# A change to a kernel

A Trainium2 kernel in Tile for eight cores. Each change is traced through the code before it is run; then its result is given, and at the end why.

## The inputs

From the reference program:

~~~python
D_MODEL = 1024
BATCH = 1
SEQ = 1024
DEPTH = 1
D_MIX = D_MODEL
ROPE_THETA = 500000.0
Q_BLOCK = 128
NSA_HEADS = 8
NSA_KV_GROUPS = 2
NSA_HPG = NSA_HEADS // NSA_KV_GROUPS
NSA_HEAD_DIM = 64
NSA_ROPE_DIM = NSA_HEAD_DIM // 4
CMP_BLOCK = 32
CMP_STRIDE = 16
CMP_HIDDEN = 4 * NSA_HEAD_DIM
SLC_BLOCK = 64
SLC_TOPK = 16
WINDOW = 512
FORCE_SCORE = 1e9
MLA_HEADS = 8
MLA_NOPE_DIM = 64
MLA_ROPE_DIM = 32
MLA_V_DIM = 64
MLA_Q_RANK = 384
MLA_KV_RANK = 256
D_FF = 2816
ALPHA = (2.0 * DEPTH) ** 0.25
BETA = (8.0 * DEPTH) ** -0.25
N_MOD = 9
EPS = 1e-5
NSA_Q = NSA_HEADS * NSA_HEAD_DIM
NSA_KV = NSA_KV_GROUPS * NSA_HEAD_DIM
NSA_GATE = 3 * NSA_HEADS
IN_SIZES = [NSA_Q] + [NSA_KV] * 6 + [NSA_GATE, MLA_Q_RANK, MLA_KV_RANK, MLA_ROPE_DIM]
D_IN = sum(IN_SIZES)
kernel_name = "hymba_nsa_mla_macaron_deepnorm_adaln"
~~~

The reference program's inputs, by name, type and shape, before any split over the cores:

~~~text
x: bfloat16 [1, 1024, 1024]
c: bfloat16 [1, 1024]
w_ada: bfloat16 [1, 1024, 9216]
b_ada: bfloat16 [1, 9216]
ln_g: bfloat16 [1, 3, 1024]
ln_b: bfloat16 [1, 3, 1024]
ffn1_wg: bfloat16 [1, 1024, 2816]
ffn1_wu: bfloat16 [1, 1024, 2816]
ffn1_wd: bfloat16 [1, 2816, 1024]
w_in: bfloat16 [1, 1024, 1976]
cmp_k_pos: bfloat16 [1, 32, 64]
cmp_k_w1: bfloat16 [1, 2048, 256]
cmp_k_w2: bfloat16 [1, 256, 64]
cmp_v_pos: bfloat16 [1, 32, 64]
cmp_v_w1: bfloat16 [1, 2048, 256]
cmp_v_w2: bfloat16 [1, 256, 64]
mla_q_norm: bfloat16 [1, 384]
mla_kv_norm: bfloat16 [1, 256]
mla_w_uq: bfloat16 [1, 384, 768]
mla_w_ukv: bfloat16 [1, 256, 1024]
w_out: bfloat16 [1, 1024, 1024]
ffn2_wg: bfloat16 [1, 1024, 2816]
ffn2_wu: bfloat16 [1, 1024, 2816]
ffn2_wd: bfloat16 [1, 2816, 1024]
~~~

## The kernel

This version passes the check below. Lines that stand in the diff are not repeated here, as marked.

~~~python
import contextlib
import ml_dtypes
import numpy as np
import concourse.bass as bass
from concourse import mybir
AX = ("core_a", "core_b", "hbm")
BF, F16, F32 = mybir.dt.bfloat16, mybir.dt.float16, mybir.dt.float32
AF, OP = mybir.ActivationFunctionType, mybir.AluOpType
AXX = mybir.AxisListType.X
ALPHA = 2.0 ** 0.25
EPS = 1e-5
NEG = -1e30
# ... lines 13 to 19 stand in the diff
        inv = (np.float32(500000.0) ** (-np.arange(half, dtype=np.float32) / np.float32(half))).astype(np.float32)
        ang = pos * inv[None, :]
        return np.cos(ang).astype(np.float32), np.sin(ang).astype(np.float32)
    c8, s8 = cs(8)
    c16, s16 = cs(16)
    rope = np.concatenate([c8, c8, -s8, s8, c16, c16, -s16, s16], 1).astype(np.float32)
    a = np.arange(128)
    q, k = a[:, None], a[None, :]
    mq = np.where(k > q, NEG, 0.0)
    wq = np.where(k <= q, NEG, 0.0)
    n = np.arange(64)
# ... lines 31 to 41 stand in the diff
    nc = tc.nc
    PE, ACT, DVE, POOL, SP = nc.tensor, nc.scalar, nc.vector, nc.gpsimd, nc.sync
    out = outs[0]
    rope_np, cbf_np, cmt_np, idf_np, oh_np, kc1_np = tables()
    rope_d = nc.inline_tensor(rope_np, name="rope_d")
    cbf_d = nc.inline_tensor(cbf_np, name="cbf_d")
    cmt_d = nc.inline_tensor(cmt_np, name="cmt_d")
    idf_d = nc.inline_tensor(idf_np, name="idf_d")
    oh_d = nc.inline_tensor(oh_np, name="oh_d")
    kc1_d = nc.inline_tensor(kc1_np, name="kc1_d")
    pid = nc.sync.partition_id()
# ... lines 53 to 59 stand in the diff
            s.insert(axis, n)
            return ap.unsqueeze(axis).to_broadcast(s)
        def allgather(dst, src, pat):
            with tc.collective(replica_groups=G8, shared_outs=[dst], sems=1) as cc:
                (s,) = cc.sems
                inc = cc.remote_dma_broadcast_einops(dst, src, remote_sem=s, repeat=pat)
                cc.wait_inc(s, inc, acquire=[dst])
        def alltoall(dst, src):
            with tc.collective(replica_groups=G8, shared_outs=[dst], sems=1) as cc:
                (s,) = cc.sems
                inc = cc.remote_dma_broadcast_einops(dst, src, remote_sem=s, rearrange="R p S f -> S p R f")
# ... lines 71 to 77 stand in the diff
        csl = P.tile([128, 1], BF, name="csl")
        ctmp = P.tile([128, 1], F32, name="ctmp")
        rows = P.tile([128, 128], BF, name="rows")
        posr = P.tile([32, 128], BF, name="posr")
        cst = P.tile([128, 128], F32, name="cst")
        posT = P.tile([128, 32], BF, name="posT")
        ones = P.tile([128, 128], BF, name="ones")
        expo = P.tile([128, 128], F32, name="expo")
# ... lines 86 to 125 stand in the diff
        lg = [cst[:, 72 + 8 * i:80 + 8 * i] for i in range(3)]
        lb = [cst[:, 96 + 8 * i:104 + 8 * i] for i in range(3)]
        wi = ins["w_in"][0].rearrange("(k p) f -> p k f", p=128)
        def load_late_weights(wout):
            SP.dma_start(out=wuq[:], in_=ins["mla_w_uq"][0].rearrange("(k p) f -> p k f", p=128))
            SP.dma_start(out=wukv[:], in_=ins["mla_w_ukv"][0].rearrange("(k p) f -> p k f", p=128))
            for kind, nm in ((0, "k"), (1, "v")):
                for h in range(2):
# ... lines 134 to 157 stand in the diff
                for wi_, ws in ((0, gs), (1, us)):
                    for m in range(2):
                        for k in range(8):
                            PE.matmul(gu[:, wi_, m], ws[f][:, k, 128 * m:128 * m + 128], uT[:, k], start=k == 0, stop=k == 7)
                th = TMP.tile([128, 2, 128], F32, name="th")
                ACT.activation(th[:], gu[:, 0], AF.Tanh, scale=0.5)
                tg = TMP.tile([128, 2, 128], F32, name="tg")
                DVE.scalar_tensor_tensor(tg[:], th[:], 1.0, gu[:, 0], OP.add, OP.mult)
                DVE.tensor_tensor(hT[:, 2 * f:2 * f + 2], tg[:], gu[:, 1], OP.mult)
            y = ps.tile([128, 8, 128], F32, name="y", tag="y", bufs=1)
            for t in range(22):
                for k in range(8):
# ... lines 170 to 208 stand in the diff
            msend = P.tile([128, b - a], F32, name="msend%d" % part)
            mrecv = P.tile([128, 8, b - a], F32, name="mrecv%d" % part)
            DVE.tensor_copy(msend[:], pm[:, a:b])
# ... lines 212 to 219 stand in the diff
        DVE.tensor_scalar(der[:, 3], ga[2], 1.0, 0.25, OP.add, OP.mult)
        for l in range(2):
            a2, b2, ag, ab = (der[:, 4 + 4 * l + i] for i in range(4))
            DVE.scalar_tensor_tensor(a2, sc[l + 1], 1.0, lg[l], OP.add, OP.mult)
            DVE.scalar_tensor_tensor(b2, sc[l + 1], 1.0, lb[l], OP.add, OP.mult)
# ... lines 225 to 243 stand in the diff
        for k in range(8):
            SP.dma_start(out=win[:, k], in_=wi[:, k])
        load_late_weights(None)
        POOL.memset(send1[64:128, :, 0:384], 0.0)
        POOL.memset(send1[:, :, 576:578], 1.0)
        POOL.memset(send1[:, :, 642:643], 1.0)
        POOL.memset(send1[:, :, 646:648], 0.0)
        SP.dma_start(out=send1[64:67, :, 128:384], in_=oh_d[:, :, :])
# ... lines 252 to 260 stand in the diff
        for n in range(4):
            a, b = 512 * n, min(512 * n + 512, 1976)
            for k in range(8):
                PE.matmul(hp[:, a:b], uT[:, k], win[:, k, a:b], start=k == 0, stop=k == 7)
        hs = WP.tile([128, 20, 64], F16, name="hs")
        ACT.copy(hs[:].rearrange("p b d -> p (b d)"), hp[:, 0:1280])
        hv = hp[:, 0:1280].rearrange("p (b d) -> p b d", d=64)
        ra = WP.tile([128, 18, 16], F32, name="ra")
        rb = WP.tile([128, 18, 16], F32, name="rb")
        DVE.tensor_tensor(ra[:], hv[:, 0:18, 0:16], bc(rp[:, 0:16], 1, 18), OP.mult)
        DVE.tensor_tensor(rb[:, :, 0:8], hv[:, 0:18, 8:16], bc(rp[:, 16:24], 1, 18), OP.mult)
        DVE.tensor_tensor(rb[:, :, 8:16], hv[:, 0:18, 0:8], bc(rp[:, 24:32], 1, 18), OP.mult)
        DVE.tensor_tensor(hs[:, 0:10, 0:16], ra[:, 0:10], rb[:, 0:10], OP.add)
# ... lines 274 to 281 stand in the diff
        ACT.activation(scr[:, 0:256], hp[:, 1688:1944], AF.Square, accum_out=ssq[:, 1:2])
        DVE.tensor_scalar(ssq[:, 0:1], ssq[:, 0:1], 1.0 / 384, EPS, OP.mult, OP.add)
        DVE.tensor_scalar(ssq[:, 1:2], ssq[:, 1:2], 1.0 / 256, EPS, OP.mult, OP.add)
        POOL.tensor_tensor(ssq[:], ssq[:], expo[:, 0:2], OP.pow)
        cqn = WP.tile([128, 640], F16, name="cqn")
        DVE.tensor_scalar(cqn[:, 0:384], hp[:, 1304:1688], ssq[:, 0:1], None, OP.mult)
        DVE.tensor_scalar(cqn[:, 384:640], hp[:, 1688:1944], ssq[:, 1:2], None, OP.mult)
        tq = ps.tile([64, 8, 128], F16, name="tq", tag="t", bufs=2)
        for h in range(8):
            PE.transpose(tq[:, h], hs[:, h], idf[:])
        ACT.mul(send1[0:64, :, 0:128], tq[:], 0.125)
        tk = ps.tile([128, 6, 128], F16, name="tk", tag="t", bufs=2)
        for g in range(2):
            PE.transpose(tk[0:64, g], hs[:, 12 + g], idf[:])
            PE.transpose(tk[0:64, 2 + g], hs[:, 16 + g], idf[:])
            PE.transpose(tk[0:64, 4 + g], hs[:, 8 + g], idf[:])
            PE.transpose(tk[64:128, 4 + g], hs[:, 10 + g], idf[:])
        for g in range(2):
            r = slice(4 * g, 4 * g + 4)
            DVE.tensor_copy(send1[0:64, r, 128:256], bc(tk[0:64, g], 1, 4))
            ACT.copy(send1[0:64, r, 256:384], bc(tk[0:64, 2 + g], 1, 4))
            DVE.tensor_copy(send1[:, r, 384:512], bc(tk[:, 4 + g], 1, 4))
            POOL.tensor_copy(send1[:, r, 512:576], bc(hs[:, 14 + g], 1, 4))
            POOL.tensor_copy(send1[:, r, 578:642], bc(hs[:, 18 + g], 1, 4))
        alltoall(recv1[:], send1[:])
        tcq = ps.tile([128, 5, 128], F16, name="tcq", tag="t", bufs=2)
        for k in range(5):
            PE.transpose(tcq[:, k], cqn[:, 128 * k:128 * k + 128], idf[:])
        cqT = WP.tile([128, 5, 128], F16, name="cqT")
        for k in range(5):
            DVE.tensor_scalar(cqT[:, k], tcq[:, k], cst[:, 120 + k:121 + k], None, OP.mult)
        qp = ps.tile([128, 2, 512], F32, name="qp", tag="mm")
        for n in range(2):
            for k in range(3):
                PE.matmul(qp[:, n, 0:384], cqT[:, k], wuq[:, k, 384 * n:384 * n + 384], start=k == 0, stop=k == 2)
        qm = WP.tile([128, 8, 96], F16, name="qm")
        km = WP.tile([128, 8, 96], F16, name="km")
        mra = WP.tile([128, 9, 32], F32, name="mra")
        mrb = WP.tile([128, 9, 32], F32, name="mrb")
        for n in range(2):
            h4 = slice(4 * n, 4 * n + 4)
            qv = qp[:, n, 0:384].rearrange("p (h d) -> p h d", d=96)
            ACT.copy(qm[:, h4, 0:64], qv[:, :, 0:64])
            DVE.tensor_tensor(mra[:, h4], qv[:, :, 64:96], bc(rp[:, 32:64], 1, 4), OP.mult)
            DVE.tensor_tensor(mrb[:, h4, 0:16], qv[:, :, 80:96], bc(rp[:, 64:80], 1, 4), OP.mult)
            DVE.tensor_tensor(mrb[:, h4, 16:32], qv[:, :, 64:80], bc(rp[:, 80:96], 1, 4), OP.mult)
        DVE.tensor_tensor(mra[:, 8], hp[:, 1944:1976], rp[:, 32:64], OP.mult)
        DVE.tensor_tensor(mrb[:, 8, 0:16], hp[:, 1960:1976], rp[:, 64:80], OP.mult)
        DVE.tensor_tensor(mrb[:, 8, 16:32], hp[:, 1944:1960], rp[:, 80:96], OP.mult)
        DVE.tensor_tensor(qm[:, :, 64:96], mra[:, 0:8], mrb[:, 0:8], OP.add)
        DVE.tensor_tensor(km[:, :, 64:96], bc(mra[:, 8], 1, 8), bc(mrb[:, 8], 1, 8), OP.add)
        kv = ps.tile([128, 2, 512], F32, name="kv", tag="mm")
        for n in range(2):
            for k in range(2):
                PE.matmul(kv[:, n], cqT[:, 3 + k], wukv[:, k, 512 * n:512 * n + 512], start=k == 0, stop=k == 1)
        kvv = kv[:].rearrange("p n (h d) -> p (n h) d", d=128)
        ACT.copy(km[:, :, 0:64], kvv[:, :, 0:64])
        DVE.tensor_copy(send2[:, :, 256:320], kvv[:, :, 64:128])
        t1 = ps.tile([96, 8, 128], F16, name="t1", tag="t", bufs=2)
        for h in range(8):
            PE.transpose(t1[:, h], qm[:, h], idf[:])
        ACT.mul(send2[0:96, :, 0:128], t1[:], 96.0 ** -0.5)
        t2 = ps.tile([96, 8, 128], F16, name="t2", tag="t", bufs=2)
        for h in range(8):
            PE.transpose(t2[:, h], km[:, h], idf[:])
        DVE.tensor_copy(send2[0:96, :, 128:256], t2[:])
# ... lines 348 to 354 stand in the diff
        AP_ = A.__enter__()
        wout = AP_.tile([128, 8, 1024], BF, name="wout")
        for hf in range(2):
            SP.dma_start(out=wout[64 * hf:64 * hf + 64], in_=ins["w_out"][0, 512 * hf:512 * hf + 512, :].rearrange("(r p) f -> p r f", p=64))
        def sbank():
# ... lines 360 to 399 stand in the diff
        ngmm = AP_.tile([128, 8], F16, name="ngmm")
        o16 = AP_.tile([128, 8, 128], F16, name="o16")
        def segs(a, b, base):
            r = []
            while a < b:
                e = min(b, a + 4 - (a - base) % 4)
                r.append((a, e))
                a = e
            return r
        def smax(q, k, i, j0, edge, dst):
            s = sbank()
            for a, b in segs(j0, i + 1, j0):
                has_d, has_e = b == i + 1, edge and a == j0
                o = 128 * (a - j0)
                PE.matmul(s[:, o:o + 128 * (b - a)], q(i), k(a, b), start=True, stop=not (has_d or has_e))
                if has_e:
                    PE.matmul(s[:, 0:128], idb, wq, start=False, stop=not has_d)
                if has_d:
                    od = 128 * (i - j0)
                    PE.matmul(s[:, od:od + 128], idb, mq, start=False, stop=True)
            DVE.tensor_reduce(dst, s[:, 0:128 * (i + 1 - j0)], AXX, OP.max)
        def expT(qa, ka, j, j1, edge):
            s = sbank()
            for a, b in segs(j, j1, 0):
                has_d, has_e = a == j, edge and b == j1
                PE.matmul(s[:, 128 * a:128 * b], ka(j), qa(a, b), start=True, stop=not (has_d or has_e))
                if has_d:
                    PE.matmul(s[:, 128 * j:128 * j + 128], idb, mqt, start=False, stop=not has_e)
                if has_e:
                    PE.matmul(s[:, 128 * (j1 - 1):128 * j1], idb, wqt, start=False, stop=True)
            pt = AP_.tile([128, 1024], F16, name="pt", tag="pt", bufs=12)
            ACT.activation(pt[:, 128 * j:128 * j1], s[:, 128 * j:128 * j1], AF.Exp)
            return pt
        def finish(o, gate):
            ov = o[:, :, 0:260].rearrange("p b (i d) -> p b i d", d=65)
            r = AP_.tile([128, 8], F32, name="rr", bufs=2)
            rv = r[:].rearrange("p (b i) -> p b i", b=2)
            DVE.tensor_scalar(rv, ov[:, :, :, 64], 1e-30, None, OP.max)
            DVE.reciprocal(r[:], r[:])
            if gate is not None:
                DVE.tensor_tensor(r[:], r[:], gate, OP.mult)
            return ov, r
        def scaled(dst, ov, r):
            for b in range(2):
# ... lines 444 to 466 stand in the diff
        for i in range(8):
            PE.matmul(pm[64:67, 128 * i:128 * i + 128], ngm[:, i], idf[:], start=True, stop=True)
        DVE.tensor_copy(recv1[64:67, :, 0:128], pm[64:67, :].rearrange("p (i t) -> p i t", t=128))
        for i in range(8):
            smax(q2, k2, i, 0, False, mxm[:, i:i + 1])
        DVE.tensor_scalar(ngmm[:], mxm[:], -1.0, 60000.0, OP.mult, OP.min)
        pm2 = sbank()
        for i in range(8):
            PE.matmul(pm2[96:97, 128 * i:128 * i + 128], ngmm[:, i:i + 1], idf[:], start=True, stop=True)
        DVE.tensor_copy(recv2[96:97, :, 0:128], pm2[96:97, :].rearrange("p (i t) -> p i t", t=128))
        oacc = AP_.tile([128, 8, 64], F32, name="oacc")
        otmp = AP_.tile([128, 8, 64], F32, name="otmp")
        gate = lambda b: recv1[:, :, 643 + b]
        def branch(qa, ka, v, w):
            pts = [expT(qa, ka, j, min(8, j + w), w == 5 and j + 4 < 8) for j in range(8)]
            o = otile()
            for i in range(8):
                js = range(max(0, i - w + 1), i + 1)
                for j in js:
                    PE.matmul(o[:, i // 4, 65 * (i % 4):65 * (i % 4) + 65], pts[j][:, 128 * i:128 * i + 128], v(j), start=j == js[0], stop=j == i)
            return o
        o = branch(q1a, ksa, lambda j: recv1[:, j, 512:577], 8)
        ov, r = finish(o, gate(1))
        scaled(oacc, ov, r)
        o = branch(q1a, kwa, lambda j: recv1[:, j, 578:643], 5)
        ov, r = finish(o, gate(2))
        scaled(otmp, ov, r)
# ... lines 494 to 506 stand in the diff
        DVE.tensor_tensor(o16[:, :, 0:64], oacc[:], otmp2[:], OP.add)
        o = branch(q2a, k2a, lambda j: recv2[:, j, 256:321], 8)
        ov, r = finish(o, None)
        scaled(o16[:, :, 64:128], ov, r)
        to = ps.tile([128, 8, 128], F16, name="to", tag="o", bufs=1)
        for i in range(8):
            PE.transpose(to[:, i], o16[:, i], idf[:])
        ACT.copy(sendo[:], to[:])
        alltoall(recvo[:], sendo[:])
        pc.__exit__(None, None, None)
        pd = tc.psum_pool(name="pd", bufs=1, reuse_waits="tile")
        ps = pd.__enter__()
        y2 = ps.tile([128, 8, 128], F32, name="y2", tag="y", bufs=1)
        for k in range(8):
# ... lines 521 to 528 stand in the diff
            DVE.tensor_scalar(xo[:, k], zt[:, k], lg[2][:, k:k + 1], lb[2][:, k:k + 1], OP.mult, OP.add)
        tx = ps.tile([128, 8, 128], BF, name="tx", tag="t", bufs=2)
        for k in range(8):
            PE.transpose(tx[:, k], xo[:, k], idb)
        xs = P.tile([128, 1024], BF, name="xs")
        ACT.copy(xs[:].rearrange("p (k f) -> p k f", k=8), tx[:])
        A.__exit__(None, None, None)
        L = tc.sbuf_pool(name="L", bufs=1, reuse_waits="tile")
        LP = L.__enter__()
        xall = LP.tile([128, 8, 1024], BF, name="xall")
        allgather(xall[:], xs[:], "R p f -> S p R f")
# ... lines 540 to 542 stand in the diff
~~~

## The check

Each version is built for the chip and then run in the instruction-level simulator with its race detector on. The run must end, and the outputs must be finite and agree with the reference within bounds. A version can fail by a data race, a semaphore race, a deadlock, NaN or inf, wrong values, a read of memory that it has not written, or a refusal by the build. The simulator fills memory that was never written with NaN and refuses most reads of bytes that still belong to an earlier tile. Tile gives a tile its slot at its first write; tiles of one tag take their slots in the order in which the code first writes them, while other ready work may be reordered; a deadlock over slots is found when the kernel is built. The race detector takes semaphore waits and drains, with what follows from them, as order. Queue order serves between TensorE's matmuls and transposes, except in the row-tile case below; on another engine it does not order a compute instruction's write after an earlier compute instruction's read, whatever the distance. It also counts as data races, when nothing orders them, two engines on one PSUM bank and 32-partition quadrant, reads included; two matmuls from different row tiles of one tiling mode into one bank and quadrant; and two Pool instructions in which different Q7 cores both read or both write the same 16 partitions, the cores being counted from each operand's start partition. A wait on an engine's compute instruction covers its earlier compute instructions. Most reads of SBUF or PSUM bytes last written under another tensor's name are refused, padding included.

## Change 1, to the kernel above

~~~diff
--- before.py
+++ after.py
@@ -13,7 +13,8 @@
 G8 = [list(range(8))]
 F1, F2 = 648, 322
 def input_shard_spec():
-    return {"x": (None, AX, None), "c": (None, AX), "w_ada": (None, AX, None)}
+    return {"c": (None, AX), "w_ada": (None, AX, None), "ffn1_wg": (None, None, AX), "ffn1_wu": (None, None, AX),
+            "ffn1_wd": (None, AX, None)}
 def tables():
     pos = np.arange(1024, dtype=np.float32)[:, None]
     def cs(half):
@@ -31,11 +32,12 @@
     cm = np.concatenate([np.where((16 * n[None, :] + 31 > 128 * i + q) | (n[None, :] == 63), NEG, 0.0) for i in range(8)], 1)
     cbf = np.concatenate([np.eye(128), mq, mq.T, wq, wq.T, cm], 1).astype(ml_dtypes.bfloat16)
     t = np.arange(1024)
-    cmt = np.where(16 * n[:, None] + 31 > t[None, :], NEG, 0.0).astype(ml_dtypes.bfloat16)
+    n2 = np.arange(128)[:, None]
+    cmt = np.where((16 * n2 + 31 > t[None, :]) | (n2 >= 63), NEG, 0.0).astype(ml_dtypes.bfloat16)
     oh = np.zeros((3, 8, 256), np.float16)
     oh[0, :, 0:128] = 1
     oh[1, :, 128:256] = 1
-    kc1 = np.zeros((3, 64), np.float16)
+    kc1 = np.zeros((3, 128), np.float16)
     kc1[2] = 1
     return rope, cbf, cmt, np.eye(128, dtype=np.float16), oh, kc1
 def kernel(tc, ins, outs):
@@ -53,7 +55,6 @@
     es = contextlib.ExitStack()
     with es:
         P = es.enter_context(tc.sbuf_pool(name="P", bufs=1))
-        FW = es.enter_context(tc.sbuf_pool(name="FW", bufs=1))
         TMP = es.enter_context(tc.sbuf_pool(name="TMP", bufs=2))
         def bc(ap, axis, n):
             s = list(ap.shape)
@@ -71,7 +72,7 @@
                 cc.wait_inc(s, inc, acquire=[dst])
         idf = P.tile([128, 128], F16, name="idf")
         cbf = P.tile([128, 640 + 512], BF, name="cbf")
-        cmt = P.tile([64, 1024], BF, name="cmt")
+        cmt = P.tile([128, 1024], BF, name="cmt")
         rp = P.tile([128, 96], F32, name="rp")
         xin = P.tile([128, 1024], BF, name="xin")
         cin = P.tile([128, 1], BF, name="cin")
@@ -86,40 +87,28 @@
         idb = cbf[:, 0:128]
         mq, mqt, wq, wqt = (cbf[:, 128 * i:128 * (i + 1)] for i in range(1, 5))
         cmq = cbf[:, 640:1152].rearrange("p (i n) -> p i n", n=64)
+        xown = ins["x"][0, bass.ds(pid * 128, 128), :]
         SP.dma_start(out=cin[:], in_=ins["c"][0, :].unsqueeze(1))
-        SP.dma_start(out=xin[:], in_=ins["x"][0])
-        SP.dma_start(out=cbf[:], in_=cbf_d[:, :])
-        SP.dma_start(out=idf[:], in_=idf_d[:, :])
-        SP.dma_start(out=rows[0:72, :], in_=ins["b_ada"][0].rearrange("(j p) -> j p", p=128))
-        SP.dma_start(out=rows[72:96, :], in_=ins["ln_g"][0].rearrange("l (k p) -> (l k) p", p=128))
-        SP.dma_start(out=rows[96:120, :], in_=ins["ln_b"][0].rearrange("l (k p) -> (l k) p", p=128))
-        SP.dma_start(out=rows[120:123, :], in_=ins["mla_q_norm"][0].rearrange("(k p) -> k p", p=128))
-        SP.dma_start(out=rows[123:125, :], in_=ins["mla_kv_norm"][0].rearrange("(k p) -> k p", p=128))
-        SP.dma_start(out=posr[:, 0:64], in_=ins["cmp_k_pos"][0])
-        SP.dma_start(out=posr[:, 64:128], in_=ins["cmp_v_pos"][0])
-        SP.dma_start(out=rp[:], in_=rope_d[bass.ds(pid * 128, 128), :])
-        SP.dma_start(out=cmt[:], in_=cmt_d[:, :])
+        ACT.dma_start(out=idb, in_=cbf_d[:, 0:128])
+        ACT.dma_start(out=rows[0:72, :], in_=ins["b_ada"][0].rearrange("(j p) -> j p", p=128))
+        ACT.dma_start(out=rows[72:96, :], in_=ins["ln_g"][0].rearrange("l (k p) -> (l k) p", p=128))
+        ACT.dma_start(out=rows[96:120, :], in_=ins["ln_b"][0].rearrange("l (k p) -> (l k) p", p=128))
+        ACT.dma_start(out=rows[120:123, :], in_=ins["mla_q_norm"][0].rearrange("(k p) -> k p", p=128))
+        ACT.dma_start(out=rows[123:125, :], in_=ins["mla_kv_norm"][0].rearrange("(k p) -> k p", p=128))
         DVE.memset(ones[:], 2.0 ** -10)
         DVE.memset(expo[:], -0.5)
         mod = P.tile([128, 72], F32, name="mod")
         der = P.tile([128, 14, 8], F32, name="der")
-        xT = P.tile([128, 8, 128], BF, name="xT")
         xa = P.tile([128, 8, 128], F32, name="xa")
         uT = P.tile([128, 8, 128], F16, name="uT")
-        zt = P.tile([128, 8, 128], F32, name="zt")
-        zz = P.tile([128, 8, 2, 128], BF, name="zz")
-        st = P.tile([128, 2, 128], F32, name="st")
-        hT = P.tile([128, 22, 128], F16, name="hT")
+        zt = P.tile([128, 8, 128], F16, name="zt")
+        zz = P.tile([128, 8, 128], BF, name="zz")
         wuq = P.tile([128, 3, 768], BF, name="wuq")
         wukv = P.tile([128, 2, 1024], BF, name="wukv")
         w1 = P.tile([128, 32, 256], BF, name="w1")
         w2 = P.tile([128, 2, 2, 64], BF, name="w2")
         send1 = P.tile([128, 8, F1], F16, name="send1")
-        recv1 = P.tile([128, 8, F1], F16, name="recv1")
         send2 = P.tile([128, 8, F2], F16, name="send2")
-        recv2 = P.tile([128, 8, F2], F16, name="recv2")
-        sendo = P.tile([128, 8, 128], F16, name="sendo")
-        recvo = P.tile([128, 8, 128], F16, name="recvo")
         sh = [mod[:, 24 * i:24 * i + 8] for i in range(3)]
         sc = [mod[:, 24 * i + 8:24 * i + 16] for i in range(3)]
         ga = [mod[:, 24 * i + 16:24 * i + 24] for i in range(3)]
@@ -134,24 +123,24 @@
                     SP.dma_start(out=w1[64 * kind:64 * kind + 64, 16 * h:16 * h + 16, :],
                                  in_=ins["cmp_%s_w1" % nm][0].rearrange("(l d) f -> d l f", d=64)[:, 16 * h:16 * h + 16, :])
                 SP.dma_start(out=w2[:, kind], in_=ins["cmp_%s_w2" % nm][0].rearrange("(m p) f -> p m f", p=128))
-        def ffn_weights(pre):
+        def ffn_weights(pre, FW):
             wg = ins[pre + "_wg"][0].rearrange("(k p) f -> p k f", p=128)
             wu = ins[pre + "_wu"][0].rearrange("(k p) f -> p k f", p=128)
             wd = ins[pre + "_wd"][0].rearrange("(t p) f -> p t f", p=128)
             gs, us, ds = [], [], []
             for f in range(11):
-                g = FW.tile([128, 8, 256], BF, name="wgt", tag="wg", bufs=4)
-                u = FW.tile([128, 8, 256], BF, name="wut", tag="wu", bufs=4)
+                g = FW.tile([128, 8, 256], BF, name="wgt", tag="wg", bufs=6)
+                u = FW.tile([128, 8, 256], BF, name="wut", tag="wu", bufs=6)
                 SP.dma_start(out=g[:], in_=wg[:, :, 256 * f:256 * f + 256])
                 SP.dma_start(out=u[:], in_=wu[:, :, 256 * f:256 * f + 256])
                 gs.append(g)
                 us.append(u)
             for t in range(11):
-                d = FW.tile([128, 2, 1024], BF, name="wdt", tag="wd", bufs=4)
+                d = FW.tile([128, 2, 1024], BF, name="wdt", tag="wd", bufs=3)
                 SP.dma_start(out=d[:], in_=wd[:, 2 * t:2 * t + 2, :])
                 ds.append(d)
             return gs, us, ds
-        def ffn(w, ps):
+        def ffn(w, ps, hT):
             gs, us, ds = w
             for f in range(11):
                 gu = ps.tile([128, 2, 2, 128], F32, name="gu", tag="gu", bufs=3)
@@ -170,39 +159,63 @@
                     PE.matmul(y[:, k], ds[t // 2][:, t % 2, 128 * k:128 * k + 128], hT[:, t], start=t == 0 and k % 4 == 0, stop=t == 21 and k % 4 == 3)
             return y
         def ln(y, gate, ps):
+            s = ps.tile([128, 2, 128], F32, name="s", tag="t", bufs=2)
             for k in range(8):
                 DVE.scalar_tensor_tensor(zt[:, k], y[:, k], gate[:, k:k + 1], xa[:, k], OP.mult, OP.add)
-            s = ps.tile([128, 2, 128], F32, name="s", tag="t", bufs=2)
-            ACT.copy(zz[:, :, 0], zt[:])
-            ACT.activation(zz[:, :, 1], zt[:], AF.Square)
+                if k % 2:
+                    ACT.activation(zz[:, k - 1:k + 1], zt[:, k - 1:k + 1], AF.Square)
             for k in range(8):
-                PE.matmul(s[:], ones[:], zz[:, k], start=k == 0, stop=k == 7)
-            ACT.copy(st[:], s[:])
+                PE.matmul(s[:, 0], ones[:], zt[:, k], start=k == 0, stop=k == 7)
+            for k in range(8):
+                PE.matmul(s[:, 1], ones[:], zz[:, k], start=k == 0, stop=k == 7)
             msq = TMP.tile([128, 128], F32, name="msq")
-            DVE.tensor_tensor(msq[:], st[:, 0], st[:, 0], OP.mult)
-            DVE.scalar_tensor_tensor(msq[:], st[:, 1], EPS, msq[:], OP.add, OP.subtract)
-            rs = TMP.tile([128, 128], F32, name="rs")
-            POOL.tensor_tensor(rs[:], msq[:], expo[:], OP.pow)
-            DVE.tensor_tensor(zt[:], zt[:], bc(st[:, 0], 1, 8), OP.subtract)
+            rs = TMP.tile([128, 128], F16, name="rs")
+            ACT.activation(msq[:], s[:, 0], AF.Square)
+            DVE.scalar_tensor_tensor(msq[:], s[:, 1], EPS, msq[:], OP.add, OP.subtract)
+            ACT.activation(msq[:], msq[:], AF.Ln)
+            ACT.activation(rs[:], msq[:], AF.Exp, scale=-0.5)
+            DVE.tensor_tensor(zt[:], zt[:], bc(s[:, 0], 1, 8), OP.subtract)
             DVE.tensor_tensor(zt[:], zt[:], bc(rs[:], 1, 8), OP.mult)
         pa = tc.psum_pool(name="pa", bufs=1)
         ps = pa.__enter__()
+        Fp = tc.sbuf_pool(name="F", bufs=1, side="right")
+        F = Fp.__enter__()
         early = tc.sbuf_pool(name="early", bufs=1)
         E = early.__enter__()
         wad = E.tile([128, 9216], BF, name="wad")
-        for a, b in ((0, 2048), (2048, 5632), (5632, 9216)):
+        wg1 = F.tile([128, 8, 352], BF, name="wg1")
+        wu1 = F.tile([128, 8, 352], BF, name="wu1")
+        wd1 = F.tile([128, 3, 1024], BF, name="wd1")
+        uF = F.tile([128, 8, 1024], F16, name="uF")
+        hF = F.tile([128, 3, 1024], F16, name="hF")
+        xv = ins["x"][0].rearrange("(t p) f -> p t f", p=128)
+        SP.dma_start(out=wad[:, 0:2048], in_=ins["w_ada"][0, :, 0:2048])
+        xps = []
+        for c in range(4):
+            xp_ = F.tile([128, 8, 256], BF, name="xp_", tag="xp", bufs=4)
+            SP.dma_start(out=xp_[:], in_=xv[:, :, 256 * c:256 * c + 256])
+            xps.append(xp_)
+        SP.dma_start(out=wg1[:], in_=ins["ffn1_wg"][0].rearrange("(k p) f -> p k f", p=128))
+        SP.dma_start(out=wu1[:], in_=ins["ffn1_wu"][0].rearrange("(k p) f -> p k f", p=128))
+        for a in (2048, 4400, 6800):
+            b = {2048: 4400, 4400: 6800, 6800: 9216}[a]
             SP.dma_start(out=wad[:, a:b], in_=ins["w_ada"][0, :, a:b])
-        w1f = ffn_weights("ffn1")
+        SP.dma_start(out=wd1[:, 0:2], in_=ins["ffn1_wd"][0, 0:256, :].rearrange("(t p) f -> p t f", p=128))
+        SP.dma_start(out=wd1[0:96, 2], in_=ins["ffn1_wd"][0, 256:352, :])
+        SP.dma_start(out=xin[:], in_=xown)
+        SP.dma_start(out=idf[:], in_=idf_d[:, :])
+        SP.dma_start(out=cbf[:, 128:1152], in_=cbf_d[:, 128:1152])
+        SP.dma_start(out=posr[:, 0:64], in_=ins["cmp_k_pos"][0])
+        SP.dma_start(out=posr[:, 64:128], in_=ins["cmp_v_pos"][0])
+        SP.dma_start(out=rp[:], in_=rope_d[bass.ds(pid * 128, 128), :])
+        SP.dma_start(out=cmt[:], in_=cmt_d[:, :])
         ACT.activation(ctmp[:], cin[:], AF.Tanh, scale=0.5)
         DVE.tensor_scalar(ctmp[:], ctmp[:], 0.5, 0.5, OP.mult, OP.add)
         DVE.tensor_tensor(csl[:], ctmp[:], cin[:], OP.mult)
         tr = ps.tile([128, 128], BF, name="tr", tag="t", bufs=2)
         PE.transpose(tr[:, 0:125], rows[0:125, :], idb[0:125, 0:125])
         DVE.tensor_copy(cst[:, 0:125], tr[:, 0:125])
-        tr2 = ps.tile([128, 128], BF, name="tr2", tag="t", bufs=2)
-        PE.transpose(tr2[:, 0:32], posr[:], idb[0:32, 0:32])
-        DVE.tensor_copy(posT[:], tr2[:, 0:32])
-        for part, (a, b) in enumerate(((0, 16), (16, 72))):
+        def mod_part(part, a, b):
             pm = ps.tile([128, 72], F32, name="pm", tag="t", bufs=2)
             for j in range(a, b):
                 PE.matmul(pm[:, j:j + 1], wad[:, 128 * j:128 * j + 128], csl[:], start=True, stop=True)
@@ -212,8 +225,43 @@
             allgather(mrecv[:], msend[:], "R p f -> S p R f")
             DVE.tensor_reduce(mod[:, a:b], mrecv[:].rearrange("p r f -> p f r"), AXX, OP.add)
             DVE.tensor_tensor(mod[:, a:b], mod[:, a:b], cst[:, a:b], OP.add)
-            if part == 0:
-                DVE.tensor_scalar(der[:, 0], sc[0], 1.0, None, OP.add)
+        mod_part(0, 0, 16)
+        DVE.tensor_scalar(der[:, 0], sc[0], 1.0, None, OP.add)
+        for k in range(8):
+            xp = ps.tile([128, 1024], BF, name="xp", tag="t", bufs=2)
+            for t in range(8):
+                PE.transpose(xp[:, 128 * t:128 * t + 128], xps[k // 2][:, t, 128 * (k % 2):128 * (k % 2) + 128], idb)
+            if k % 2:
+                DVE.tensor_scalar(uF[:, k], xp[:], der[:, 0, k:k + 1], sh[0][:, k:k + 1], OP.mult, OP.add)
+            else:
+                ACT.activation(uF[:, k], xp[:], AF.Identity, scale=der[:, 0, k:k + 1], bias=sh[0][:, k:k + 1])
+        MR = (128, 128, 96)
+        def gu_mm(gu, n, m, ks):
+            r = MR[m]
+            for k in ks:
+                for wi_, ws in ((0, wg1), (1, wu1)):
+                    PE.matmul(gu[0:r, wi_], ws[:, k, 128 * m:128 * m + r], uF[:, k, 512 * n:512 * n + 512], start=k == 0, stop=k == 7)
+        def gu_act(gu, n, m):
+            r = MR[m]
+            th = TMP.tile([128, 512], F16, name="th1")
+            ACT.activation(th[0:r], gu[0:r, 0], AF.Tanh, scale=0.5)
+            tg = TMP.tile([128, 512], F16, name="tg1")
+            DVE.scalar_tensor_tensor(tg[0:r], th[0:r], 1.0, gu[0:r, 0], OP.add, OP.mult)
+            DVE.tensor_tensor(hF[0:r, m, 512 * n:512 * n + 512], tg[0:r], gu[0:r, 1], OP.mult)
+        def gu_tile():
+            return ps.tile([128, 2, 512], F32, name="gu1", tag="gu", bufs=3)
+        gus = [gu_tile() for _ in range(3)]
+        for k in range(6):
+            for m in range(3):
+                gu_mm(gus[m], 0, m, (k,))
+        for m in range(3):
+            gu_mm(gus[m], 0, m, (6, 7))
+            gu_act(gus[m], 0, m)
+        for m in range(3):
+            g = gu_tile()
+            gu_mm(g, 1, m, range(8))
+            gu_act(g, 1, m)
+        mod_part(1, 16, 72)
         early.__exit__(None, None, None)
         DVE.tensor_scalar(der[:, 1], ga[0], 1.0, 0.25, OP.add, OP.mult)
         DVE.tensor_scalar(der[:, 2], ga[1], 1.0, None, OP.add)
@@ -225,19 +273,6 @@
             DVE.tensor_tensor(b2, b2, sh[l + 1], OP.add)
             DVE.tensor_scalar(ag, lg[l], ALPHA, None, OP.mult)
             DVE.tensor_scalar(ab, lb[l], ALPHA, None, OP.mult)
-        xp = ps.tile([128, 8, 128], BF, name="xp", tag="t", bufs=2)
-        for k in range(8):
-            PE.transpose(xp[:, k], xin[:, 128 * k:128 * k + 128], idb)
-        DVE.tensor_copy(xT[:], xp[:])
-        ACT.mul(xa[:], xT[:], ALPHA)
-        for k in range(8):
-            DVE.tensor_scalar(uT[:, k], xT[:, k], der[:, 0, k:k + 1], sh[0][:, k:k + 1], OP.mult, OP.add)
-        def post_ln(l):
-            a2, b2, ag, ab = (der[:, 4 + 4 * l + i] for i in range(4))
-            for k in range(8):
-                DVE.tensor_scalar(uT[:, k], zt[:, k], a2[:, k:k + 1], b2[:, k:k + 1], OP.mult, OP.add)
-                ACT.activation(xa[:, k], zt[:, k], AF.Identity, scale=ag[:, k:k + 1], bias=ab[:, k:k + 1])
-        y1 = ffn(w1f, ps)
         W = tc.sbuf_pool(name="W", bufs=1, reuse_waits="tile")
         WP = W.__enter__()
         win = WP.tile([128, 8, 1976], BF, name="win")
@@ -252,9 +287,57 @@
         POOL.memset(send2[96:128, :, 0:256], 0.0)
         POOL.memset(send2[96:97, :, 128:256], 1.0)
         POOL.memset(send2[:, :, 320:322], 1.0)
+        xo_ = ps.tile([128, 8, 128], BF, name="xo_", tag="t", bufs=2)
+        for k in range(8):
+            PE.transpose(xo_[:, k], xin[:, 128 * k:128 * k + 128], idb)
+        ACT.mul(xa[:], xo_[:], ALPHA)
+        tr2 = ps.tile([128, 128], BF, name="tr2", tag="t", bufs=2)
+        PE.transpose(tr2[:, 0:32], posr[:], idb[0:32, 0:32])
+        DVE.tensor_copy(posT[:], tr2[:, 0:32])
+        ACT.preload_act_table_set("natural_log_exp_and_others")
+        def post_ln(l):
+            a2, b2, ag, ab = (der[:, 4 + 4 * l + i] for i in range(4))
+            for k in range(8):
+                if k % 2:
+                    DVE.tensor_scalar(uT[:, k], zt[:, k], a2[:, k:k + 1], b2[:, k:k + 1], OP.mult, OP.add)
+                else:
+                    ACT.activation(uT[:, k], zt[:, k], AF.Identity, scale=a2[:, k:k + 1], bias=b2[:, k:k + 1])
+            for k in range(8):
+                POOL.tensor_scalar(xa[:, k], zt[:, k], ag[:, k:k + 1], ab[:, k:k + 1], OP.mult, OP.add)
+        yss = [F.tile([128, 8, 2, 128], F16, name="ys", tag="xp", bufs=4) for p in range(4)]
+        yrs = [F.tile([128, 8, 256], F16, name="yr%d" % p) for p in range(4)]
+        with tc.collective(replica_groups=G8, shared_outs=[t[:] for t in yrs], sems=4) as cc:
+            for p in range(4):
+                for n in range(2):
+                    yt = gu_tile()
+                    for c in range(2):
+                        k = 2 * p + c
+                        for t in range(3):
+                            r = MR[t]
+                            PE.matmul(yt[:, c], wd1[0:r, t, 128 * k:128 * k + 128], hF[0:r, t, 512 * n:512 * n + 512], start=t == 0, stop=t == 2)
+                    dst = yss[p][:, 4 * n:4 * n + 4].rearrange("p s c t -> p c s t")
+                    src = yt[:].rearrange("p c (s t) -> p c s t", t=128)
+                    if n:
+                        DVE.tensor_copy(dst, src)
+                    else:
+                        ACT.copy(dst, src)
+                inc = cc.remote_dma_broadcast_einops(yrs[p][:], yss[p][:].rearrange("p s c t -> p s (c t)"), remote_sem=cc.sems[p], rearrange="R p S f -> S p R f")
+                cc.wait_inc(cc.sems[p], inc, acquire=[yrs[p][:]])
+        y1 = gu_tile()[:].rearrange("p a (b t) -> p (a b) t", t=128)
+        for p in range(4):
+            for r in range(8):
+                PE.matmul(y1[:, 2 * p:2 * p + 2], idf[:], yrs[p][:, r], start=r == 0, stop=r == 7)
         ln(y1, der[:, 1], ps)
         post_ln(0)
         pa.__exit__(None, None, None)
+        Fp.__exit__(None, None, None)
+        FWp = tc.sbuf_pool(name="FW", bufs=1, side="right", reuse_waits="tile")
+        FW = FWp.__enter__()
+        hT = FW.tile([128, 22, 128], F16, name="hT")
+        recv1 = FW.tile([128, 8, F1], F16, name="recv1")
+        recv2 = FW.tile([128, 8, F2], F16, name="recv2")
+        sendo = FW.tile([128, 8, 128], F16, name="sendo")
+        recvo = FW.tile([128, 8, 128], F16, name="recvo")
         pb = tc.psum_pool(name="pb", bufs=1, reuse_waits="tile")
         ps = pb.__enter__()
         hp = ps.tile([128, 2048], F32, name="hp")
@@ -274,8 +357,10 @@
         DVE.tensor_tensor(hs[:, 12:14, 0:16], ra[:, 12:14], rb[:, 12:14], OP.add)
         DVE.tensor_tensor(hs[:, 16:18, 0:16], ra[:, 16:18], rb[:, 16:18], OP.add)
         gsg = WP.tile([128, 24], F32, name="gsg")
-        ACT.activation(gsg[:], hp[:, 1280:1304], AF.Tanh, scale=0.5)
-        DVE.tensor_scalar(send1[:, :, 643:646], gsg[:].rearrange("p (h b) -> p h b", b=3), 0.5, 0.5, OP.mult, OP.add)
+        ACT.activation(gsg[:], hp[:, 1280:1304], AF.Exp, scale=-1.0)
+        DVE.tensor_scalar(gsg[:], gsg[:], 1.0, None, OP.add)
+        DVE.reciprocal(gsg[:], gsg[:])
+        DVE.tensor_copy(send1[:, :, 643:646], gsg[:].rearrange("p (h b) -> p h b", b=3))
         ssq = WP.tile([128, 2], F32, name="ssq")
         scr = WP.tile([128, 384], F32, name="scr")
         ACT.activation(scr[:], hp[:, 1304:1688], AF.Square, accum_out=ssq[:, 0:1])
@@ -348,7 +433,7 @@
         alltoall(recv2[:], send2[:])
         pb.__exit__(None, None, None)
         W.__exit__(None, None, None)
-        w2f = ffn_weights("ffn2")
+        w2f = ffn_weights("ffn2", FW)
         pc = tc.psum_pool(name="pc", bufs=1, reuse_waits="tile")
         ps = pc.__enter__()
         A = tc.sbuf_pool(name="A", bufs=1, reuse_waits="tile")
@@ -360,40 +445,48 @@
             return ps.tile([128, 1024], F32, name="sb", tag="s", bufs=3)
         bh = AP_.tile([128, 4], F32, name="bh")
         kcv = AP_.tile([128, 1024], F16, name="kcv")
-        DVE.tensor_copy(kcv[:].rearrange("p (r t) -> p r t", t=128), recv1[:, :, 384:512])
         xb = AP_.tile([128, 4, 63], F32, name="xb")
+        hbs = [sbank(), sbank()]
+        for m in range(2):
+            for l in range(32):
+                for kind in range(2):
+                    rr = slice(64 * kind, 64 * kind + 64)
+                    PE.matmul(hbs[kind][:, m:m + 1], w1[rr, l, 128 * m:128 * m + 128], posT[rr, l:l + 1], start=l == 0, stop=l == 31)
         for kind in range(2):
-            rr = slice(64 * kind, 64 * kind + 64)
-            hb = sbank()
+            DVE.tensor_copy(bh[:, 2 * kind:2 * kind + 2], hbs[kind][:, 0:2])
+        POOL.tensor_copy(kcv[:].rearrange("p (r t) -> p r t", t=128), recv1[:, :, 384:512])
+        hids = [sbank(), sbank()]
+        for m in range(2):
+            for l in range(32):
+                for kind in range(2):
+                    rr = slice(64 * kind, 64 * kind + 64)
+                    PE.matmul(hids[kind][:, 64 * m:64 * m + 63], w1[rr, l, 128 * m:128 * m + 128], kcv[rr, l:l + 993:16], start=l == 0, stop=l == 31)
+        for kind in range(2):
             for m in range(2):
-                for l in range(32):
-                    PE.matmul(hb[:, 64 * m:64 * m + 1], w1[rr, l, 128 * m:128 * m + 128], posT[rr, l:l + 1], start=l == 0, stop=l == 31)
-            DVE.tensor_copy(bh[:, 2 * kind:2 * kind + 2], hb[:, 0:128].rearrange("p (m n) -> p m n", n=64)[:, :, 0])
-            hid = sbank()
-            for m in range(2):
-                for l in range(32):
-                    PE.matmul(hid[:, 64 * m:64 * m + 63], w1[rr, l, 128 * m:128 * m + 128], kcv[rr, l:l + 993:16], start=l == 0, stop=l == 31)
-            for m in range(2):
-                DVE.tensor_scalar(xb[:, 2 * kind + m], hid[:, 64 * m:64 * m + 63], bh[:, 2 * kind + m:2 * kind + m + 1], None, OP.add)
+                DVE.tensor_scalar(xb[:, 2 * kind + m], hids[kind][:, 64 * m:64 * m + 63], bh[:, 2 * kind + m:2 * kind + m + 1], None, OP.add)
         g1 = AP_.tile([128, 4, 63], F32, name="g1")
         DVE.tensor_tensor(g1[:], xb[:], xb[:], OP.mult)
         DVE.tensor_scalar(g1[:], g1[:], 0.044715, 1.0, OP.mult, OP.add)
         DVE.tensor_tensor(g1[:], g1[:], xb[:], OP.mult)
-        ACT.activation(g1[:], g1[:], AF.Tanh, scale=0.7978845608028654)
+        ACT.activation(g1[:], g1[:], AF.Exp, scale=-2.0 * 0.7978845608028654)
+        DVE.tensor_scalar(g1[:], g1[:], 1.0, None, OP.add)
+        DVE.reciprocal(g1[:], g1[:])
         gl = AP_.tile([128, 4, 63], F16, name="gl")
-        DVE.scalar_tensor_tensor(gl[:], g1[:], 1.0, xb[:], OP.add, OP.mult)
-        kcm = AP_.tile([67, 64], F16, name="kcm")
-        vcm = AP_.tile([64, 66], F16, name="vcm")
+        DVE.tensor_tensor(gl[:], g1[:], xb[:], OP.mult)
+        kcm = AP_.tile([128, 128], F16, name="kcm")
+        vcm = AP_.tile([128, 66], F16, name="vcm")
+        POOL.memset(kcm[:], 0.0)
+        POOL.memset(vcm[:], 0.0)
         SP.dma_start(out=kcm[64:67, :], in_=kc1_d[:, :])
-        DVE.memset(vcm[:, 64:66], 1.0)
+        POOL.memset(vcm[:, 64:66], 1.0)
         kp = sbank()
         for m in range(2):
             PE.matmul(kp[0:64, 0:63], w2[:, 0, m], gl[:, m], start=m == 0, stop=m == 1)
-        DVE.tensor_scalar(kcm[0:64, 0:63], kp[0:64, 0:63], 0.5, None, OP.mult)
+        DVE.tensor_copy(kcm[0:64, 0:63], kp[0:64, 0:63])
         vp = sbank()
         for m in range(2):
             PE.matmul(vp[0:63, 0:64], gl[:, 2 + m], w2[:, 1, m], start=m == 0, stop=m == 1)
-        DVE.tensor_scalar(vcm[0:63, 0:64], vp[0:63, 0:64], 0.5, None, OP.mult)
+        DVE.tensor_copy(vcm[0:63, 0:64], vp[0:63, 0:64])
         mx = AP_.tile([128, 8, 3], F32, name="mx")
         mxm = AP_.tile([128, 8], F32, name="mxm")
         ngm = AP_.tile([128, 8, 3], F16, name="ngm")
@@ -444,23 +537,23 @@
                 DVE.tensor_tensor(dst[:, 4 * b:4 * b + 4], ov[:, b, :, 0:64], bc(r[:, 4 * b:4 * b + 4], 2, 64), OP.mult)
         def otile():
             return ps.tile([128, 2, 512], F32, name="ob", tag="o", bufs=1)
-        q1 = lambda i: recv1[0:64, i, 0:128]
-        q1a = lambda a, b: recv1[0:67, a:b, 0:128]
-        ks_ = lambda a, b: recv1[0:64, a:b, 128:256]
-        kw_ = lambda a, b: recv1[0:64, a:b, 256:384]
-        ksa = lambda j: recv1[0:67, j, 128:256]
-        kwa = lambda j: recv1[0:67, j, 256:384]
-        q2 = lambda i: recv2[0:96, i, 0:128]
-        k2 = lambda a, b: recv2[0:96, a:b, 128:256]
-        q2a = lambda a, b: recv2[0:97, a:b, 0:128]
-        k2a = lambda j: recv2[0:97, j, 128:256]
+        q1 = lambda i: recv1[:, i, 0:128]
+        q1a = lambda a, b: recv1[:, a:b, 0:128]
+        ks_ = lambda a, b: recv1[:, a:b, 128:256]
+        kw_ = lambda a, b: recv1[:, a:b, 256:384]
+        ksa = lambda j: recv1[:, j, 128:256]
+        kwa = lambda j: recv1[:, j, 256:384]
+        q2 = lambda i: recv2[:, i, 0:128]
+        k2 = lambda a, b: recv2[:, a:b, 128:256]
+        q2a = lambda a, b: recv2[:, a:b, 0:128]
+        k2a = lambda j: recv2[:, j, 128:256]
         for i in range(8):
             smax(q1, ks_, i, 0, False, mx[:, i, 0:1])
             smax(q1, kw_, i, max(0, i - 4), i >= 4, mx[:, i, 1:2])
         sc_ = sbank()
+        PE.matmul(sc_[:, 0:512], idb, cbf[:, 640:1152], start=True, stop=False)
         for i in range(8):
-            PE.matmul(sc_[:, 64 * i:64 * i + 63], q1(i), kcm[0:64, 0:63], start=True, stop=False)
-            PE.matmul(sc_[:, 64 * i:64 * i + 63], idb, cmq[:, i, 0:63], start=False, stop=True)
+            PE.matmul(sc_[:, 64 * i:64 * i + 64], q1(i), kcm[:, 0:64], start=False, stop=i == 7)
         DVE.tensor_reduce(mx[:, :, 2:3], sc_[:, 0:512].rearrange("p (i n) -> p i n", n=64)[:, :, 0:63], AXX, OP.max)
         DVE.tensor_scalar(ngm[:], mx[:], -1.0, 60000.0, OP.mult, OP.min)
         pm = sbank()
@@ -494,13 +587,13 @@
         DVE.tensor_tensor(oacc[:], oacc[:], otmp[:], OP.add)
         s = sbank()
         for b in range(2):
-            PE.matmul(s[0:63, 512 * b:512 * b + 512], kcm[:, 0:63], q1a(4 * b, 4 * b + 4), start=True, stop=False)
-            PE.matmul(s[0:63, 512 * b:512 * b + 512], idb[0:63, 0:63], cmt[0:63, 512 * b:512 * b + 512], start=False, stop=True)
-        ptc = AP_.tile([64, 1024], F16, name="ptc")
-        ACT.activation(ptc[0:63, :], s[0:63, :], AF.Exp)
+            PE.matmul(s[:, 512 * b:512 * b + 512], kcm[:], q1a(4 * b, 4 * b + 4), start=True, stop=False)
+            PE.matmul(s[:, 512 * b:512 * b + 512], idb, cmt[:, 512 * b:512 * b + 512], start=False, stop=True)
+        ptc = AP_.tile([128, 1024], F16, name="ptc")
+        ACT.activation(ptc[:], s[:], AF.Exp)
         o = otile()
         for i in range(8):
-            PE.matmul(o[:, i // 4, 65 * (i % 4):65 * (i % 4) + 65], ptc[0:63, 128 * i:128 * i + 128], vcm[0:63, 0:65], start=True, stop=True)
+            PE.matmul(o[:, i // 4, 65 * (i % 4):65 * (i % 4) + 65], ptc[:, 128 * i:128 * i + 128], vcm[:, 0:65], start=True, stop=True)
         ov, r = finish(o, gate(0))
         otmp2 = AP_.tile([128, 8, 64], F32, name="otmp2")
         scaled(otmp2, ov, r)
@@ -521,8 +614,10 @@
             for r in range(8):
                 PE.matmul(y2[:, k], wout[:, r, 128 * k:128 * k + 128], recvo[:, r], start=r == 0, stop=r == 7)
         ln(y2, der[:, 2], ps)
+        ACT.preload_act_table_set("exp_and_others")
         post_ln(1)
-        y3 = ffn(w2f, ps)
+        y3 = ffn(w2f, ps, hT)
+        ACT.preload_act_table_set("natural_log_exp_and_others")
         ln(y3, der[:, 3], ps)
         xo = P.tile([128, 8, 128], BF, name="xo")
         for k in range(8):
@@ -540,3 +635,4 @@
         SP.dma_start(out=out[0].rearrange("(r p) f -> p r f", p=128), in_=xall[:])
         pd.__exit__(None, None, None)
         L.__exit__(None, None, None)
+        FWp.__exit__(None, None, None)
~~~

### Trace

1. Hunks in order.
 - Shard spec: `x` becomes whole; `ffn1_wg`/`wu` split to 352 columns, `ffn1_wd` to 352 rows.
 - Tables: `cmt` 128 rows, `kc1` [3,128].
 - Pools: `FW` leaves the outer stack; `F`, then `FW`, open on the right side. `hT`, `recv1`, `recv2`, `sendo`, `recvo` move from `P` to `FW`.
 - Loads: some move to the ACT queue.
 - `P`: `xT`, `st` go; `zt`, `zz` halve.
 - `ffn_weights`: `bufs` go from 4/4/4 to 6/6/3.
 - `ln`: Ln/Exp, `s` read from PSUM.
 - FFN1: hidden dimension split over cores, four-part exchange with 4 semaphores, tags "gu", "t", "xp".
 - `post_ln`: `xa` on Pool.
 - Gates and gelu by Exp; compression loops interleaved over `hbs`, `hids`.
 - Attention operands widened to 128 partitions.
 - Table preloads, `FWp` exit.

2. Does the FFN1 split index correctly? 2816/8 = 352 = 128+128+96, matching `MR = (128, 128, 96)`. m=0 takes columns 0:128, m=1 128:256, m=2 256:352. `wd1[:, 0:2]` holds rows 0:256 and `wd1[0:96, 2]` rows 256:352; the matmul reads `wd1[0:r, t, ...]` and `hF[0:r, t, ...]`, so the unwritten rows 96:128 are never touched. `gu_act` also stops at `0:r`. Consistent.

3. PSUM in `pa`: "gu" is [128,2,512] fp32 = 4096 B = 2 banks, times 3 = 6. "t" is at most 2 KiB (`xp`, `xo_`), times 2 = 2. Total 8 of 8 banks. In `yt`, c=0 and c=1 lie in separate banks. In `y1`, p=0 and p=1 share a bank, with `start=r == 0` on each; p=0 has finished its eight adds before p=1 clears the bits, and cleared bits leave the data. This closes.

4. Exchange: for p=0, n=0 writes `yss[0][:, 0:4]` and n=1 writes `4:8`, both c; all 4096 B are written before the send. `yss` shares tag "xp" with four `xp_` tiles of 4096 B, read by transposes far earlier; the slots turn over with Tile's releases. Each p sends before `cc.wait_inc(cc.sems[p], ...)`, each on its own semaphore, so no part waits on a later one, and two parts cannot fill one count. p=3 is the same as p=0. Destination `S p R f` puts sender R in `yrs[p][:, R]`, and `y1` sums r=0..7. Correct.

5. Is `recv1` unsafe now that it lies on bytes of `F`? `FW` is opened with `reuse_waits="tile"`, and `xall` in pool `L`, likewise a collective destination on reused bytes, has the same form: the destination is declared in `shared_outs=[dst]`, so Tile knows which tile the peers write. No unordered write follows from the printed lines.

6. Wide operands: do rows 67:128 hold written zeros? `POOL.memset(send1[64:128, :, 0:384], 0.0)` fills them and the all-to-all carries them. The first `smax` meets q rows 64:67 = 0, so the one-hot rows add nothing. For `q2`, `POOL.memset(send2[96:128, :, 0:256], 0.0)` does the same. `kcm` is zeroed, then gets rows 64:67 by DMA and 0:64 by DVE, all tracked. `cmt` masks n2 >= 63, so `ptc` rows 63:128 are exp of about -1e30, which is 0. Values hold.

7. `sc_`: one bank opened by `start=True` over 512 columns, then eight adds of 64 columns with `start=False`; i=7 ends at 512. All bits of those columns are set, so each adds. Correct.

8. Row tiles: `hbs[0]` receives rows 0:64 and `hbs[1]` rows 64:128, in separate tiles and therefore separate banks. `hids[1]` takes a freed slot only after DVE has read the old tile. The Trainium skill's PSUM page requires different row tiles to stay out of one bank at once; they do.

9. `ln`: `DVE.tensor_tensor(zt[:], zt[:], bc(s[:, 0], 1, 8), ...)` has a single PSUM input, legal. `POOL.tensor_scalar(xa...)` reads only SBUF. `gl = x*sigmoid(2u)` equals tanh gelu without the factor 0.5, and the 0.5 is gone from `kcm` and `vcm`. Correct.

10. Space. In the attention phase `P`, `TMP`, `FW` and `A` are all open: `A` is entered after `w2f = ffn_weights("ffn2", FW)`, and `FWp.__exit__` is the last line. Bytes per partition:
 - `P`: idf 256, cbf 2304, cmt 2048, rp 384, xin 2048, cin/csl/ctmp 8, rows 256, posr 256, cst 512, posT 64, ones 256, expo 512, mod 288, der 448, xa 4096, uT/zt/zz 6144, wuq 4608, wukv 4096, w1 16384, w2 512, send1 10368, send2 5152, msend/mrecv 2592, xo and xs 4096: 67688.
 - `TMP`, two of each: th 1024, tg 1024, th1 1024, tg1 1024, msq 512, rs 256: 9728.
 - `FW`: 6·4096 + 6·4096 + 3·4096 = 61440; hT 5632, recv1 10368, recv2 5152, sendo and recvo 4096: 86688.
 - `A`: wout 16384, pt 12·2048 = 24576, six tiles of 2048 (kcv, o16, oacc, otmp, otmp2, ptc) 12288, small ones 3180: 56428.
 Sum: 220532.

11. What is the limit? The Trainium skill's SBUF page gives 224 KiB active and about 208 KiB = 212992 B usable once the DMA-descriptor scratch is taken. 220532 exceeds that by 7540 B before padding.

12. Does the same count contradict the passing kernel? Old `P`: 67688 + xT 2048, zt 2048, zz 2048, st 1024, hT 5632, recv1 10368, recv2 5152, sendo/recvo 4096 = 100104. Old `TMP` 6144, `FW` 12·4096 = 49152, `A` 56300. Total 211700, under 212992 by 1292 B. The count agrees, and shows the old kernel already filled the space. The change frees 7168 in `P`, adds 3584 in `TMP`, 12288 in `FW` and 128 in `A`: net +8832.

13. Could the pools overlap to save it? Slots are per tag, and `th1`/`tg1` have names different from `th`/`tg`, so they share nothing. The right side only moves `FW` to the other end of the same bytes. The `W` phase, 67688+9728+86688+46056 = 210160, would fit; the attention phase does not.

14. Weighing: dataflow, semaphores, banks and values all close in the printed lines. The one fault is the attention-phase total, about 7.4 KiB above the usable partition, certain on every schedule if the scratch is reserved, and met at build time before any simulation. The remaining doubt is whether the builder reserves the full 16 KiB; against 224 KiB the kernel would fit. The forecast is a refusal for lack of SBUF space.

Verdict before the run: the build refuses it (chance of passing: 40 in 100).

### Result

The version was refused by the build.

~~~text
ValueError: Not enough space for pool "A" with 55.21875 kb per partition, max_allocated=0 in MemoryType.SB. There was 47.5 kb per partition left
Pool allocated at kernel.py:487
~~~

## Trying a fix

Steps 10 and 11 found this. Pool "A" wants 55.21875 kb; 47.5 kb remain, 7.71875 kb short. The repair must free that much, and one 4 KiB slot each from `wg` and `wu`, raised to six, frees 8 while keeping them above the old four.

~~~diff
--- before.py
+++ after.py
@@ -130,6 +130,6 @@
             gs, us, ds = [], [], []
             for f in range(11):
-                g = FW.tile([128, 8, 256], BF, name="wgt", tag="wg", bufs=6)
-                u = FW.tile([128, 8, 256], BF, name="wut", tag="wu", bufs=6)
+                g = FW.tile([128, 8, 256], BF, name="wgt", tag="wg", bufs=5)
+                u = FW.tile([128, 8, 256], BF, name="wut", tag="wu", bufs=5)
                 SP.dma_start(out=g[:], in_=wg[:, :, 256 * f:256 * f + 256])
                 SP.dma_start(out=u[:], in_=wu[:, :, 256 * f:256 * f + 256])
~~~

`FW` shrinks by 8 KiB, so 55.5 kb should remain for the 55.21875 kb of `A`, a margin of 0.28125 kb. Slot turnover keeps the form it had with four buffers, so a new slot deadlock is unlikely. The larger risk is a fault that the refusal hid, above all in the PSUM groups, the four-part exchange or the received tiles on reused bytes, since nothing has yet been simulated. Chance of passing: 66 in 100.

The patched version produced NaN or inf.

~~~text
concourse.bass_interp.WorkerFailure: Worker process crashed during simulation: 1 (exit code 1), 2 (exit code 1), 3 (exit code 1), 4 (exit code 1), 5 (exit code 1), 6 (exit code 1), 7 (exit code 1), 8 (exit code 1)
Worker 1 raised bass_rust.NonfiniteError: dt.float32@g1_1229_set:[[252, 128], [1, 252]]_acted has 430 nonfinite elements, 1.3330853174603174%
(The other workers' errors are in this exception's `raised`, and on stderr.)
~~~

### A second try, on top of the first

The build now accepts the kernel, so the space fault is gone; it hid this one. Worker 1's message puts 430 nonfinite elements at `g1`, a [128, 252] activation. The change replaced a Tanh, which saturates, by Exp with scale -2.0 * 0.7978845608028654, about -1.596. fp32 exp overflows above about 88.7, so every argument below about -55.6 gives inf; `xb` near -10 already gives -10 - 0.0447 * 1000 = -54.7. The reciprocal would turn inf into the right 0, but the inf is refused first. A repair can bound the argument from below. Clamping at -50 keeps exp near e^79.8 and the product with `xb` negligible. The gate's Exp of `hp[:, 1280:1304]` with scale -1.0 has the same slip below -88.7; a clamp at -80 mends it.

~~~diff
--- before.py
+++ after.py
@@ -358,5 +358,6 @@
         DVE.tensor_tensor(hs[:, 16:18, 0:16], ra[:, 16:18], rb[:, 16:18], OP.add)
         gsg = WP.tile([128, 24], F32, name="gsg")
-        ACT.activation(gsg[:], hp[:, 1280:1304], AF.Exp, scale=-1.0)
+        DVE.tensor_scalar(gsg[:], hp[:, 1280:1304], -80.0, None, OP.max)
+        ACT.activation(gsg[:], gsg[:], AF.Exp, scale=-1.0)
         DVE.tensor_scalar(gsg[:], gsg[:], 1.0, None, OP.add)
         DVE.reciprocal(gsg[:], gsg[:])
@@ -469,4 +470,5 @@
         DVE.tensor_scalar(g1[:], g1[:], 0.044715, 1.0, OP.mult, OP.add)
         DVE.tensor_tensor(g1[:], g1[:], xb[:], OP.mult)
+        DVE.tensor_scalar(g1[:], g1[:], -50.0, None, OP.max)
         ACT.activation(g1[:], g1[:], AF.Exp, scale=-2.0 * 0.7978845608028654)
         DVE.tensor_scalar(g1[:], g1[:], 1.0, None, OP.add)
~~~

With the clamps, the exponents stay below 80, so both Exp results, their sums with 1.0 and the reciprocals are finite, and the clamped values still round to a gate or gelu of practically zero. No tile is added, so the margin in `A` stands, and Tile orders the extra DVE read of `hp`. What remains is the unseen attention tail, the second exchange and the final comparison. Chance of passing: 77 in 100.

The patched version passed the check.

The run confirms that both patches together pass; on a chip the patched version was not run. They cure the space fault and the `g1` overflow, giving up one prefetch slot each of `wg` and `wu`. Nothing shows the gate clamp to be needed: the first try's run reported no inf there. "-54.7" still lies short of -55.6; overflow begins at `xb` near -10.1. "Stay below 80" should read at most 80, which the gate reaches.

## Why change 1 failed

The deciding rule is the build's: padded, the pools open together must fit in one partition, near the 208 KiB of the Trainium skill's SBUF page. Before the change only 928 B were free. Twelve slots of 4096 B in `FW` and the smaller `TMP` kept that version inside, although `xT`, `st` and the wider `zt` and `zz` cost `P` 7168 B more; the change added a net 8832 B.

The second fault has its own rule, the simulator's: a float32 output of an `ACT.activation`, as `g1` is, must be finite at the instruction that writes it, even where a later `reciprocal` would turn inf into 0. Tanh protected these lines before the change, since it saturates at -1 and 1 for any argument. The Exp form of the same gelu is bounded only if its argument is. The clamp supplies that bound and changes only values that are practically zero. Where the reciprocal of inf is 0, `gl` comes out as zero with the clamp or without it, so the clamp answers the check and does not mend a wrong output.

On a chip. The build refuses this version, so no program exists and nothing reaches a chip.

The trace in hindsight. The forecast was right. Steps 10 to 12 decided it: the unpadded 56428 for "A" becomes 56544 with padding, and the estimated excess of 7540 B is really 7904. Step 12's 1292 B under the limit, also unpadded, is really 928 B. The result settles step 14's doubt: the builder's limit lies near 208 KiB, not 224.

Step 14 called the space the one fault, but step 9 had checked the algebra of `gl` and not the range of `AF.Exp`, and the first try's run met inf in `g1`. Step 5 rested on likeness to `xall`; the patched version keeps that placement and passed.

To carry over. When a change raises `bufs`, adds tags or widens tiles in a pool that stays open into a later phase, add up, padded, every pool open in each phase against the usable 208 KiB per partition, above all where the earlier kernel had little left. Where Exp replaces Tanh, check the range of its argument as well as the algebra.
